# A change to a kernel

A Trainium2 kernel in raw Bass. Each change is traced through the code before it is run; then its result is given, and at the end why.

## The inputs

From the reference program:

~~~python
D_MODEL = 1024
BATCH = 1
SEQ = 512
DEPTH = 1
HEAD_DIM = 64
SWA_HEADS = 8
SWA_KV_HEADS = 2
SWA_WINDOW = 128
DSA_HEADS = 8
DSA_KV_RANK = 128
IDX_HEADS = 8
IDX_DIM = 64
IDX_TOPK_MAX = 256
DSA_QBLOCK = 128
REL_BUCKETS = 32
REL_MAX_DIST = 128
N_SELF_HEADS = SWA_HEADS + DSA_HEADS
MEM_LEN = 256
MEM_HEADS = 4
MEM_HEAD_DIM = D_MODEL // MEM_HEADS
D_FF = 4 * D_MODEL
DN_ALPHA = (2.0 * DEPTH) ** 0.25
DN_BETA = (8.0 * DEPTH) ** -0.25
LN_EPS = 1e-5
NEG_INF = -1e30
IN_SPLITS = (SWA_HEADS * HEAD_DIM,
             SWA_KV_HEADS * HEAD_DIM,
             SWA_KV_HEADS * HEAD_DIM,
             DSA_HEADS * HEAD_DIM,
             DSA_KV_RANK,
             IDX_HEADS * IDX_DIM,
             IDX_DIM,
             IDX_HEADS)
D_IN = sum(IN_SPLITS)
MIX_WIDTH = (SWA_HEADS + DSA_HEADS) * HEAD_DIM
DEPTH_2 = 2
NUM_MIXERS = 4
RMS_EPS = 1e-6
ROPE_THETA = 500000.0
ATTN_BLOCK = 128
SSM_D_INNER = 2 * D_MODEL
SSM_HEAD_DIM = 64
SSM_D_STATE = 128
SSM_N_GROUPS = 8
def setup_inputs(seed=0):
    out = dict(first_inputs(seed))
    for name, value in second_inputs(seed + 1).items():
        if name != "x":
            out[name + "_2"] = value
    return out
def setup_inputs(seed=0):
    import zlib
    import numpy as np
    out = dict(_drawn_inputs(seed))
    spreads = {}
    factors = {'ln_emb_b': 3.269,
     'b_in': 5.532,
     'swa_sinks': 8.0,
     'dsa_kv_norm_g': 7.299,
     'idx_k_ln_g': 5.038,
     'idx_k_ln_b': 8.0,
     'b_o': 4.535,
     'ln1_b': 3.667,
     'xa_bq': 8.0,
     'xa_bkv': 7.695,
     'xa_bo': 4.431,
     'ln2_b': 3.874,
     'b_up': 7.208,
     'b_down': 5.194,
     'ln3_b': 3.869,
     'final_norm_w_2': 2.852,
     'ssm_conv_b_2': 2.93,
     'ssm_D_2': 6.553,
     'ssm_norm_w_2': 3.889,
     'mla_q_norm_w_2': 8.0,
     'mla_kv_norm_w_2': 8.0}
    for name, (base, spread) in spreads.items():
        noise = np.random.default_rng([zlib.crc32(name.encode()), seed]).standard_normal(out[name].shape)
        drawn = base * np.exp(spread * noise) if base else spread * noise
        out[name] = __import__('jax').numpy.asarray(drawn.astype(out[name].dtype))
    for name, factor in factors.items():
        out[name] = (out[name] * factor).astype(out[name].dtype)
    return out
~~~

## The kernel

This version passes the check below. Parts that the changes do not touch are left out, as marked.

~~~python
import concourse.bass as bass
from concourse import mybir
from contextlib import ExitStack
from collections import deque
import numpy as np
F32 = mybir.dt.float32
F32R = mybir.dt.float32r
ACT = mybir.ActivationFunctionType
ALU = mybir.AluOpType
AX = mybir.AxisListType.X
T, D = 512, 1024
ALPHA = 2.0 ** 0.25
EPS1, EPS2 = 1e-5, 1e-6
NEG = -1e30
GONE = -3e38
UNIT = 2048
NRAW, NSPL = 3, 3
def _slab(w, cols):
    w = w[:, cols]
    k = w.shape[0] // 128
    return w.reshape(k, 128, w.shape[1]).transpose(1, 0, 2).reshape(128, -1)
def _pad(w, n):
    return np.concatenate([w, np.zeros((w.shape[0], n - w.shape[1]), w.dtype)], axis=1)
def weight_units():
    u = []
    def full(key, k, n, fn):
        u.append((key, k * n, fn))
    ar = np.arange
    qa, qb, cb, iq, ik = 0, 768, 1280, 1408, 1920
    for m in range(4):
        full("wk", 8, 256, lambda I, c=ar(256 * m, 256 * m + 256): _slab(I["xa_wkv"][0], c))
# ... lines 32 to 42 stand in the diff
        full("qb", 8, 256, lambda I, c=ar(qb + o, qb + o + 256): _slab(I["w_in"][0], c))
    def by_rows(key, name):
        for r in (0, 512):
            for o in (0, 512):
                full(key, 4, 512, lambda I, r=r, o=o: _slab(I[name][0][r:r + 512], ar(o, o + 512)))
    by_rows("wo", "w_o")
    for m in range(4):
        full("xq", 8, 256, lambda I, c=ar(256 * m, 256 * m + 256): _slab(I["xa_wq"][0], c))
    by_rows("xo", "xa_wo")
    def up(c):
        for m in range(4):
            full("up", 8, 256, lambda I, o=1024 * c + 256 * m: _slab(I["w_up"][0], ar(o, o + 256)))
    def down(c):
        if c == 3:
            for r in (3072, 3584):
                for o in (0, 512):
                    full("down", 4, 512, lambda I, r=r, o=o: _slab(I["w_down"][0][r:r + 512], ar(o, o + 512)))
            return
        for m in range(4):
            full("down", 8, 256,
                 lambda I, r=1024 * c, o=256 * m: _slab(I["w_down"][0][r:r + 1024], ar(o, o + 256)))
    up(0)
    for c in range(4):
        if c < 3:
            up(c + 1)
        down(c)
    def ssm_out(r, k):
        w = min(2048 // k // 256 * 256, 1024)
        for o in range(0, 1024, w):
            full("so", k, w, lambda I, o=o: _slab(I["ssm_out_w_2"][0][r:r + 128 * k], ar(o, o + w)))
    for g in range(8):
        for key, cols in [("xs", ar(2048 + 256 * g, 2304 + 256 * g)),
                          ("bc", np.concatenate([ar(4096 + 128 * g, 4224 + 128 * g), ar(5120 + 128 * g, 5248 + 128 * g)])),
                          ("z", ar(256 * g, 256 * g + 256))]:
            if g == 5 and key == "z":
                ssm_out(0, 8)
            full(key, 8, 256, lambda I, c=cols: _slab(I["ssm_in_w_2"][0], c))
            if g == 0 and key == "bc":
                full("dt", 8, 128, lambda I: _slab(_pad(I["ssm_in_w_2"][0], 6272), ar(6144, 6272)))
# ... lines 82 to 130 left out
NCOL = sum(n for _, n, _ in column_list())
# ... lines 132 to 134 left out
NROW = sum(n for _, n, _ in row_list())
# ... lines 136 to 163 left out
    def wait_ge(self, sem, n):
        if self.passed.get(sem.name, 0) < n:
            self.passed[sem.name] = n
            self.engine.wait_ge(sem, n)
class Order:
# ... lines 169 to 174 left out
    def add(self, step, signals, slots):
# ... lines 176 to 181 left out
        for what, key, how in slots:
# ... lines 183 to 185 left out
            else:
                i, _, pool = self.place[key]
# ... lines 188 to 192 left out
def program(nc, x, memT, wall, cols, rows, cst, hot, table, wuk, wuv, out, scr):
    ctx = ExitStack()
    with ctx:
# ... lines 196 to 202 left out
        def on(sem, *step, i=None):
            return S(sem), order.value(sem, step, i)
# ... lines 205 to 207 left out
        top = [base]
        def sb(name, shape, dt=F32, at=None):
            n = 4
            for s in shape[1:]:
                n *= s
            off = top[0] if at is None else at
            if at is None:
                top[0] += (n + 31) // 32 * 32
            assert off + n <= 229344, (name, off + n)
            return nc.alloc_sbuf_tensor_at(name, shape, dt, offset=off)
        raw = [sb(f"raw{i}", [128, UNIT]) for i in range(NRAW)]
        whi = [sb(f"whi{i}", [128, UNIT], F32R) for i in range(NSPL)]
        wlo = [sb(f"wlo{i}", [128, UNIT], F32R) for i in range(NSPL)]
        x_at = top[0]
        XH = sb("XH", [128, 8, T], F32R)
        XL = sb("XL", [128, 8, T], F32R)
        b_at = top[0]
        BH = sb("BH", [128, 8, T], F32R)
        BL = sb("BL", [128, 8, T], F32R)
        R = sb("R", [128, 8, T])
        C = sb("C", [128, NCOL])
        rw_at = top[0]
        RW = sb("RW", [128, NROW])
        kt_at = top[0]
        KT = sb("KT", [128, 5 * 128])
        ident, tri, stri, causal, flip = (KT[:, 128 * i:128 * i + 128] for i in range(5))
        on1k = sb("on1k", [128, 128])
        on256 = sb("on256", [128, 128])
        on1 = sb("on1", [128, 128])
        epst = sb("epst", [128, 2])
        tmps = [sb(f"tmp{i}", [128, T]) for i in range(4)]
        stat_at = top[0]
        rstd = sb("rstd", [128, T])
        LNS = sb("LNS", [128, 4, 24])
        top[0] = stat_at + 4096
        kv_at = top[0] = (top[0] + 127) // 128 * 128
        KM = sb("KM", [128, 8, 256])
        VM = sb("VM", [128, 2, D])
        pb = top[0]
        banks = [ctx.enter_context(nc.psum_tensor(f"ps{i}", [128, 512], F32)) for i in range(8)]
        BIAS = sb("BIAS", [128, 16, 256])
        HOT = sb("HOT", [33, 768 + 16], at=pb)
        RR = sb("RR", [8, 768], at=pb + 3200)
        BFL = sb("BFL", [128, 16, 256], at=pb + 16384)
        MEM = sb("MEM", [128, 8, 256], at=b_at)
        MH = sb("MH", [128, 8, 256], F32R, at=b_at + 8192)
        ML = sb("ML", [128, 8, 256], F32R, at=b_at + 16384)
        XTOK = [sb("XTA", [128, 2, D], at=pb + 8192), sb("XTB", [128, 2, D], at=b_at + 24576)]
        top[0] = pb + 16384
        QA = sb("QA", [128, 4, T])
        KA = sb("KA", [128, 2, T])
        VA = sb("VA", [128, 4, 128])
# ... lines 260 to 269 stand in the diff
        CBT = sb("CBT", [128, T], at=b_at + 24576)
        IKW = sb("IKW", [128, T], at=b_at + 26624)
        IKT = sb("IKT", [128, T], at=b_at + 24576)
        CK = sb("CK", [128, 4, 128], at=b_at + 26624)
        VAT = sb("VAT", [128, T], at=b_at + 28672)
        CT = sb("CT", [128, T], at=b_at + 30720)
        LG = [sb(f"LG{i}", [128, 4, T], at=x_at + 8192 * i) for i in range(3)]
        PT = sb("PT", [128, 4, T], at=x_at + 24576)
        OLAT = sb("OLAT", [128, 8, T], at=pb + 8192)
        WUK = sb("WUK", [128, 4, 128], at=stat_at)
        WUV = sb("WUV", [128, 8, 64], at=stat_at + 2048)
        top[0] = pb
        QX = sb("QX", [128, 8, T])
        PX = sb("PX", [128, 2, 4, 256])
        PXT = sb("PXT", [128, 4, T])
        mxx = sb("mxx", [128, 32])
        top[0] = kv_at
        B2H = sb("B2H", [128, 8, T], F32R)
        B2L = sb("B2L", [128, 8, T], F32R)
        top[0] = kv_at
        DT = sb("DT", [128, 4, 32])
        AA = sb("AA", [128, 4, 32])
        DTE = sb("DTE", [128, 4, 32])
        DEC = sb("DEC", [128, 4, 32])
        negA = sb("negA", [32, 1])
        XS = [sb(f"XS{i}", [128, 2, T]) for i in range(2)]
        BT = [sb(f"BT{i}", [128, T]) for i in range(2)]
        CTs = [sb(f"CTs{i}", [128, T]) for i in range(2)]
        ZS = [sb(f"ZS{i}", [128, 2, T]) for i in range(2)]
        XDT = [sb(f"XDT{i}", [128, 256]) for i in range(2)]
        XDE = [sb(f"XDE{i}", [128, 256]) for i in range(2)]
        BTK = [sb("BTK0", [128, 128], at=rw_at + 128), sb("BTK1", [128, 128])]
        CBM = [sb(f"CBM{i}", [128, 128]) for i in range(2)]
        IDR = sb("IDR", [32, 32], F32R, at=rw_at)
        ACH = sb("ACH", [32, T], F32R, at=stat_at)
        ACL = sb("ACL", [32, T], F32R, at=stat_at + 2048)
        ACUM = sb("ACUM", [128, 4, 32], at=kt_at + 2048)
        DTT = sb("DTT", [32, 6, T], at=top[0])
        ESG = sb("ESG", [128, 4, T])
# ... lines 309 to 311 left out
        top[0] = kv_at
# ... lines 313 to 316 left out
        QC = sb("QC", [128, 5, T], at=top[0])
# ... lines 318 to 325 left out
        pools = {"ps": banks, "tmp": tmps, "LG": LG, "QL": QLS, "mx": mxs, "mb": mbs, "XDT": XDT, "XDE": XDE,
                 "BTK": BTK, "CBM": CBM, "STT": STT, "GY": [GY], "PM": PM, "PMT": PMT, "mm": mms}
        def slot(*key):
            i, _, pool = order.place[key]
# ... lines 330 to 338 left out
        for name, n, _ in column_list():
# ... lines 340 to 345 left out
        for name, n, _ in row_list():
# ... lines 347 to 351 left out
        units = [(k, w) for k, w, _ in weight_units()]
        offs = [0]
        for _, w in units:
# ... lines 355 to 357 left out
        for i, (key, _) in enumerate(units):
# ... lines 359 to 363 left out
        DRAIN = {"wk": "a_km", "iq": "a_win", "cbik": "a_win", "qa": "a_win", "kv": "a_win", "qb": "a_win",
                 "wo": "d_res", "xo": "d_res", "down": "d_res", "so": "d_res", "mo": "d_res", "xq": "a_qx",
                 "up": "a_up", "xs": "d_cv", "bc": "d_cv", "z": "a_z", "dt": "a_dt", "mz": "a_mz"}
        EPOCH = {"iq": 0, "cbik": 0, "qa": 0, "kv": 0, "qb": 0, "xq": 1, "up": 2, "xs": "r0", "bc": "r0", "z": "r0",
# ... lines 368 to 382 left out
        def up_unit(c, u_):
            return place["up"][4 * c + u_]
        def down_unit(c, u_):
            return place["down"][4 * c + u_]
        def pj_slots(u, m, j, part):
            key, K, tiles, mode, _ = info[u]
# ... lines 389 to 472 left out
        def one(signal_n, key, pool, sem, at=0):
# ... lines 474 to 530 left out
        def scan1(g, c):
# ... lines 532 to 534 left out
            if c < 3:
                slots += [("open", ("st", g, c), "ps"), ("open", ("STT", g, c), "STT")]
                signals.update(p_st=1, d_st=2 if c else 1)
                slots += [("close", ("BTK", g, c), [("p_st", 0)]), ("close", ("XDE", g, c), [("p_st", 0)]),
                          ("close", ("st", g, c), [("d_st", 0)])]
# ... lines 540 to 580 left out
        def many(names, keys_sems, **signals):
            slots = [("open", k, "ps") for k, _ in keys_sems]
            return signals, slots + [("close", k, s) for k, s in keys_sems]
        SPEC = {
# ... lines 585 to 588 left out
            "st": lambda e, tb: ({"d_bn": 3}, []),
# ... lines 590 to 594 left out
            "rb1": lambda i: one({"p_fl": 1, "a_bias": 1}, ("fl", i), "ps", "a_bias"),
            "sq": squares,
            "rs": lambda e, j: ({"a_rs": 2}, [("close", ("var", e, j), [("a_rs", 1)])]),
            "nm": normed,
# ... lines 599 to 601 left out
            "bt0": lambda: ({"p_bt": 1, "d_bt": 21, "a_bt": 12},
# ... lines 603 to 629 left out
            "mv": lambda u_, j, part: ({"p_mv": 1, "a_vm": 1} if part else {},
                                       [("close", ("mv", u_, j), [("a_vm", 0)])] if part else [("open", ("mv", u_, j), "ps")]),
# ... lines 632 to 670 left out
        def emit(kind, *a):
            order.add((kind, *a), *SPEC[kind](*a))
        at = [0]
# ... lines 674 to 679 left out
        def project(key, tiles, K, meta=None):
            u = at[0]
            assert units[u][0] == key, (units[u], key)
            info[u] = (key, K, tiles, "all", meta)
            for m in range(tiles):
                emit("pj", u, m, None, 0)
                if K == 8:
                    yield
                    emit("pj", u, m, None, 1)
                yield
            unit_done()
# ... lines 691 to 716 left out
        def half_in(keys, metas=(None, None)):
            us = [at[0] + i for i in range(len(keys))]
            for u, key, meta in zip(us, keys, metas):
# ... lines 720 to 729 left out
        def run(*gens):
            for g in gens:
                for _ in g:
                    pass
        def chain(*gens):
            for g in gens:
                yield from g
        def weave(main, side, ratio=1.0):
            due, on_ = 0.0, True
            for _ in main:
# ... lines 740 to 744 left out
        def between(first_, norms, second=None):
            for _ in range(8):
                next(first_)
            weave(first_, norms[0], norms[2])
            if second is not None:
                for i in range(8):
                    next(second)
                    for _ in range(2 if i > 2 else 0):
# ... lines 753 to 757 left out
        def token_turn(e, second, halves_in):
            out_ = token_out(e)
            inner = e == "f"
            def go(g, n=1):
                for _ in range(n):
                    next(g, None)
            def norms(j, qs):
                for q in qs:
                    emit("nm", e, j, q)
            go(out_, 2)
            emit("st", e, 0)
# ... lines 769 to 771 left out
            emit("st", e, 1)
# ... lines 773 to 776 left out
            emit("st", e, 2)
            norms(0, (0, 1))
            if inner:
# ... lines 780 to 787 left out
                emit("st", e, 3)
                run(out_)
            else:
# ... lines 791 to 794 left out
                emit("st", e, 3)
# ... lines 796 to 799 left out
            emit("tp", e, 1)
            norms(1, (0, 1))
            if not inner:
                go(second)
            norms(1, (2, 3))
            if inner:
                for _ in range(halves_in - 5):
                    go(inside[1], 2)
                    go(second)
                run(inside[1])
            else:
                go(second, halves_in - 4)
                for j in range(2):
                    emit("al", e, j)
            run(second)
        def rms_norm(e, j):
            for q in range(5):
                emit("sq", e, j, q)
                yield
            emit("rs", e, j)
            yield
            for q in range(2):
                emit("nm", e, j, q)
                yield
            emit("nm", e, j, 2)
        def split_first():
            for u in range(NSPL):
                low[u] = "d_lo"
                emit("split", u)
        emit("init")
        emit("mem", 0)
        low.update({0: "d_lo", 1: "d_lo", 2: "g_lo"})
        emit("split", 0)
        emit("mem", 1)
        emit("split", 1)
        def values(us):
            for u_ in us:
                for j in range(2):
                    for part in range(2):
# ... lines 839 to 845 stand in the diff
        key_steps(2)
        emit("st", 0, 0)
        emit("ap", 0, 0)
        key_steps(2)
        emit("split", 2)
        emit("st", 0, 1)
        emit("ap", 0, 1)
        key_steps(4)
        emit("rb0")
        key_steps(1)
        emit("tp", 0, 0)
        emit("st", 0, 2)
        key_steps(2)
        emit("nm", 0, 0, 0)
        emit("ap", 0, 2)
        emit("nm", 0, 0, 1)
        key_steps(2)
        emit("st", 0, 3)
        emit("nm", 0, 0, 2)
        emit("ap", 0, 3)
        emit("nm", 0, 0, 3)
        key_steps(7)
        emit("tp", 0, 1)
# ... lines 869 to 882 stand in the diff
        def highest(n):
# ... lines 884 to 907 stand in the diff
        run(highest(3))
        run(main)
        emit("va")
        blocks = [("s", n) for n in range(4)] + [("d", n, g) for n in (1, 2, 3, 0) for g in range(2)]
        def block(i):
            return blocks[i] if 0 <= i < len(blocks) else ("", 0)
        def early_logits(i):
            w, n, *g = block(i)
            if w == "s":
                emit("sl", n, 0)
            elif w == "d":
                emit("dl", n, g[0])
        def late_logits(i):
            w, n, *g = block(i)
            if w == "s":
                emit("sl", n, 1)
        def exponentials(i, half):
            w, n, *g = block(i)
            if w == "s":
                emit("ex", "s", n, half, 0)
            elif w == "d":
                emit("ex", "d", n, g[0], half)
        def each(kind, i):
            w, n, *g = block(i)
            for g_ in (g if w != "s" else (1,) if kind == "rd" else range(2)):
                emit(kind, *((n, g_) if kind == "db" else (w, n, g_)))
        def queries(i):
            w, n, *g = block(i)
            if w == "d":
                emit("dq", n, g[0])
        def attention_values(i):
            w, n, *g = block(i)
            if w:
                emit("sv" if w == "s" else "do", n, *g)
        def scaled(i):
            w, n, *g = block(i)
            if w:
                emit("ss" if w == "s" else "ds", n, *g)
        beside = chain(*(project("wo", 4, 4) for _ in range(2)))
# ... lines 947 to 979 left out
        weave(chain(project("xq", 2, 8, 2), project("xq", 2, 8, 3), project("xo", 4, 4), project("xo", 4, 4)),
              zipped(cross(h) for h in range(4)), 0.8)
        def ff_up(c, u0=0):
            for u_ in range(u0, 4):
                yield from project("up", 2, 8, (c, u_))
        def ff_down(c, n=4):
            for u_ in range(n):
                yield from project("down", 2, 8, (c, u_))
# ... lines 988 to 993 left out
        run(project("down", 4, 4, (3, 0)), project("down", 4, 4, (3, 0)))
        def group_in(g):
            if g:
                yield from project("xs", 2, 8, g)
                yield from project("bc", 2, 8, g)
            else:
                yield from half_in(("xs", "bc"), (0, 0))
                yield from project("dt", 1, 8)
            yield from project("z", 2, 8, g)
# ... lines 1003 to 1020 left out
        def gated(g):
            return chain(*(emits(kind, g) for kind in ("g2", "g3", "g4")))
# ... lines 1023 to 1031 left out
        for g in range(1, 8):
            main = group_in(g)
            if g == 1:
                next(main)
                emit("dc0")
                for _ in range(2):
                    next(main)
                emit("dc1")
                next(main)
                group_end(0)
                weave(main, chain(pauses(4), scans(0)), 1.6)
            elif g == 5:
                beside = turn(4)
                weave(chain(project("xs", 2, 8, 5), project("bc", 2, 8, 5)), (next(beside) for _ in range(8)), 1.0)
                weave(chain(*(project("so", 2, 8, 0) for _ in range(4)), project("z", 2, 8, 5)), beside, 0.3)
            elif g == 7:
                weave(main, chain(turn(6), gated(6)), 1.1)
            else:
                weave(main, turn(g - 1), 1.0)
            group_end(g)
        weave(chain(*(project("so", 2, 6, 1) for _ in range(4))), chain(pauses(4), scans(7), gated(7)), 1.9)
        def latents_in():
            for i, _ in enumerate(half_in(("cq", "cq"))):
# ... lines 1055 to 1059 left out
        weave(project("cq", 2, 8), chain(emits("lt", 0), emits("lq", 3), emits("lq", 4)), 1.0)
        def gate_in(p):
            yield from project("mz", 2, 8, p)
            emit("zs", p)
        def pair_in(p):
            yield from project("uq", 3, 3, p)
# ... lines 1066 to 1091 left out
        def paced(main, steps, side, n, early=(0, 1, 2)):
            done = 0
            for i, _ in enumerate(main):
# ... lines 1095 to 1097 left out
        def mla_out(i):
            for _ in range(2):
                yield from project("mo", 4, 4, i)
# ... lines 1101 to 1103 left out
        for p in range(1, 8):
            before_ = [gate_in(p - 1)] if p > 1 else []
            if p in (3, 5, 7):
                paced(chain(*before_, mla_out((p - 3) // 2), pair_in(p)), 18, heads_of, 8)
            else:
                paced(chain(*before_, pair_in(p)), 10 if p > 1 else 6, heads_of, 8, (0, 1, 2) if p > 1 else (1, 3, 4))
        paced(chain(gate_in(7), project("mo", 8, 2, 3)), 12, heads_of, 10)
# ... lines 1111 to 1133 left out
        def x_low(e, j, k):
            if e in (0, 1, 2):
                return on("d_xl", "nm", e, j, k // 2, i=k % 2 + 1)
            q = (k + 1) // 3
            return on("d_xl", "nm", e, j, q, i=k + 1 - (0, 2, 5)[q])
        def x_high(e, j, k):
            if e in (0, 1, 2):
                return on("a_xh", "nm", e, j, k // 2, i=k % 2 + 1)
            return on("a_xh", "nm", e, j, k // 3, i=k % 3 + 1)
# ... lines 1143 to 1173 left out
        def tensor_program(e):
# ... lines 1175 to 1185 left out
            def right(u, k, j, lo):
                key, K, tiles, mode, meta = info[u]
                if key == "wk":
# ... lines 1189 to 1222 left out
            def pj(u, m, j, part):
# ... lines 1224 to 1226 left out
                o_ = o_[:, span(j)] if mode == "in" else o_[:, 0:256] if mode == "out" or key == "wk" else o_[:, :]
# ... lines 1228 to 1231 left out
                def product(w, lo, k):
                    x = right(u, k, j, lo)
                    return mm(o_, w[:, k, c], x if key == "wk" else x[:, span(j)], k == 0 and w is h and not lo,
# ... lines 1235 to 1255 left out
            def rb1(i):
# ... lines 1257 to 1308 left out
            def bt0():
# ... lines 1310 to 1317 left out
            def bt1():
                bi = taken(e, "bi1")
                e.wait_ge(*on("d_bt", "bt0", i=16))
# ... lines 1321 to 1324 left out
                e.wait_ge(*on("d_bt", "bt0"))
# ... lines 1326 to 1328 left out
            def ix(n, h):
# ... lines 1330 to 1333 left out
                e.wait_ge(*on("a_win", *last_part(first["iq"] + 1, 1, None)))
# ... lines 1335 to 1417 left out
            def mv(u_, j, part):
                u = place["wv"][u_]
                h, l = weights(u, 8)
                c = slice(128 * j, 128 * j + 128)
                o_ = (slot("mv", u_, j) if part else taken(e, "mv", u_, j))[:, 0:256]
# ... lines 1423 to 1505 left out
            def g1(g, c):
# ... lines 1507 to 1521 left out
                if c < 3:
                    o_ = taken(e, "st", g, c)
# ... lines 1524 to 1594 left out
            play(dict(pj=pj, to=to, tp=tp, rb0=rb0, rb1=rb1, sq=sq, bt0=bt0, bt1=bt1, ix=ix, va=va, sl=sl, dq=dq, dl=dl, tu=tu, rc=rc,
                      sv=sv, do=do, mv=mv, uv=uv, cs=cs, ct=ct, cv=cv, dc0=dc0, dc1=dc1, sx=sx, g0=g0, g1=g1, g3=g3, lt=lt,
                      kn=kn, vv=vv, qk=qk, pt=pt, pv=pv))
        def scalar_program(e):
# ... lines 1599 to 1629 left out
            def rb1(i):
                e.wait_ge(*on("p_fl", "rb1", i))
                act(BIAS[:, 2 * i:2 * i + 2, :], slot("fl", i)[:, :].rearrange("p (a b) -> p a b", a=2), ACT.Copy
                    ).then_inc(S("a_bias"), 1)
            def sq(ep, j, q):
                hs = span(j)
                for k in (2 * q, 2 * q + 1):
# ... lines 1637 to 1639 left out
                    if ep == "r0":
                        e.wait_ge(*on("d_n", "nm", "f", j, k // 2, i=k % 2 + 1))
# ... lines 1642 to 1649 left out
            def ap(ep, tb):
                mean, var, rs_, nm_ = (LNS[:, tb, 12 + i:13 + i] for i in range(4))
                step = ("ap", ep, tb)
                e.wait_ge(*on("d_bn", "st", ep, tb))
# ... lines 1654 to 1661 left out
            def nm(ep, j, q):
# ... lines 1663 to 1665 left out
                if ep in (0, 1, 2):
                    if ep in PREV:
                        e.wait_ge(*x_last(PREV[ep]))
                    for f in range(2):
                        k = 2 * q + f
                        e.wait_ge(*on("d_n", "nm", ep, j, q, i=f + 1))
                        act(XH[:, k, hs], R[:, k, hs], ACT.Copy).then_inc(S("a_xh"), 1)
                    return
                for k in range(3 * q, min(3 * q + 3, 8)):
                    e.wait_ge(*x_last(PREV[ep]))
                    e.wait_ge(*on("d_n", "nm", ep, j, q, i=k - 3 * q + 1))
# ... lines 1677 to 1684 left out
            def pj(u, m, j, part):
# ... lines 1686 to 1692 left out
                ps = bank[:, 0:256] if key == "wk" else bank[:, :]
                if key == "wk":
                    e.wait_ge(S("s_c"), 16)
                    act(KM[:, 2 * meta + m, :], ps, ACT.Identity, col("xa_bkv", 2 * meta + m)).then_inc(S("a_km"), 1)
                elif key in ("iq", "cbik", "qa", "qb"):
# ... lines 1698 to 1710 left out
                elif key == "up":
                    c, u_ = meta
                    k = 2 * u_ + m
# ... lines 1714 to 1730 left out
                elif key == "dt":
                    x, e_, u_, l_, q_, s_ = (DTT[:, i, :] for i in range(6))
                    step = ("pj", u, m, j, part)
                    act(x, ps[0:32, :], ACT.Identity, col("ssm_dt_bias_2")[0:32, :]).then_inc(S("a_dt"), 1)
                    act(u_, ps[0:32, :], ACT.Abs, col("ssm_dt_bias_2")[0:32, :]).then_inc(S("a_dt"), 1)
                    e.wait_ge(*on("a_dt", *step, i=2))
                    act(e_, u_, ACT.Exp, scale=-1.0).then_inc(S("a_dt"), 1)
                    e.wait_ge(*on("d_dt", *step, i=1))
                    act(l_, u_, ACT.Ln).then_inc(S("a_dt"), 1)
# ... lines 1740 to 1766 left out
            def bt0():
                bc, bi, buf, IKn = slot("bc"), slot("bi"), taken(e, "bt"), index_keys()
                for j in range(4):
                    e.wait_ge(*on("d_bt", "bt0", i=6))
                    act(buf[:, 64 * j:64 * j + 64], IKn[:, j, 0:64], ACT.Square, accum=st[:, 16 + j:17 + j]).then_inc(S("a_bt"), 1)
                e.wait_ge(*on("a_bt", "bt0", i=4))
                e.wait_ge(*on("g_on", "init"))
                act(st[:, 20:24], st[:, 16:20], ACT.Ln, epst[:, 0:1], 1.0 / 64).then_inc(S("a_bt"), 1)
                e.wait_ge(*on("a_bt", "bt0", i=5))
                act(st[:, 20:24], st[:, 20:24], ACT.Exp, scale=-0.5).then_inc(S("a_bt"), 1)
                for j in range(4):
                    c = slice(128 * j, 128 * j + 128)
                    act(buf[:, c], bc[:, c], ACT.Square, accum=st[:, j:j + 1]).then_inc(S("a_bt"), 1)
                e.wait_ge(*on("a_bt", "bt0", i=10))
                act(st[:, 4:8], st[:, 0:4], ACT.Ln, epst[:, 0:1], 1.0 / 128).then_inc(S("a_bt"), 1)
                e.wait_ge(*on("a_bt", "bt0", i=11))
                act(st[:, 4:8], st[:, 4:8], ACT.Exp, scale=-0.5).then_inc(S("a_bt"), 1)
            def bt1():
                e.wait_ge(*on("p_bt", "bt1", i=1))
                e.wait_ge(*on("d_bt", "bt0"))
# ... lines 1787 to 1835 left out
            def mv(u_, j, part):
                if part:
                    e.wait_ge(*on("p_mv", "mv", u_, j, part))
                    act(VM[:, j, 256 * u_:256 * u_ + 256], slot("mv", u_, j)[:, 0:256], ACT.Copy).then_inc(S("a_vm"), 1)
# ... lines 1840 to 1860 left out
            def dc1():
# ... lines 1862 to 1867 left out
                e.wait_ge(*on("d_xl", "nm", "r0", 1, 2))
# ... lines 1869 to 1961 left out
            play(dict(init=init, mem=mem, split=split, rb1=rb1, sq=sq, rs=rs, ap=ap, nm=nm, al=al, pj=pj, bt0=bt0, bt1=bt1, ix=ix, va=va,
                      ex=ex, tu=tu, rc=rc, ss=ss, dq=dq, mv=mv, uv=uv, ce=ce, ct=ct, cv=cv, dc1=dc1, sx=sx,
                      gate=gate, g0=g0, g2=g2, g3=g3, g4=g4, lq=lq, lt=lt, kn=kn, vv=vv, zs=zs, qk=qk, pt=pt, pv=pv))
        def vector_program(e):
# ... lines 1966 to 1992 left out
            def st_(ep, tb):
# ... lines 1994 to 1999 left out
                e.wait_ge(*on("d_bn", "st", ep, tb, i=2))
                nc.vector.bn_aggr(LNS[:, tb, 12:14], LNS[:, tb, 0:12]).then_inc(S("d_bn"), 1)
            def ap(ep, tb):
                mean, var, rs_, nm_ = (LNS[:, tb, 12 + i:13 + i] for i in range(4))
                e.wait_ge(*on("d_bn", "st", ep, tb))
# ... lines 2005 to 2008 left out
            def nm(ep, j, q):
                hs = span(j)
                if ep in (0, 1, 2, "f"):
# ... lines 2012 to 2017 left out
                    for f in range(2 if ep != "f" else 0):
                        k = 2 * q + f
                        e.wait_ge(*on("d_n", "nm", ep, j, q, i=f + 1))
                        e.wait_ge(*on("a_xh", "nm", ep, j, q, i=f + 1))
# ... lines 2022 to 2024 left out
                def low_part(k):
                    e.wait_ge(*on("a_xh", "nm", ep, j, k // 3, i=k % 3 + 1))
# ... lines 2027 to 2038 left out
            def pj(u, m, j, part):
# ... lines 2040 to 2043 left out
                if key in ("wo", "xo", "down", "so", "mo"):
# ... lines 2045 to 2051 left out
                    else:
                        e.wait_ge(*on("d_n", "nm", "r0" if key == "so" else "r1", 1, 2))
                    ps = slot("pj", u, m, j)
                    tt(R[:, k, hs], ps[:, 0:hs.stop - hs.start], R[:, k, hs], ALU.add).then_inc(S("d_res"), 1)
                elif key == "up":
                    c, u_ = meta
                    k = 2 * u_ + m
# ... lines 2059 to 2073 left out
                elif key == "dt":
                    x, e_, u_, l_, q_, s_ = (DTT[:, i, :] for i in range(6))
# ... lines 2076 to 2078 left out
                    ts(u_, e_, 1.0, None, ALU.add).then_inc(S("d_dt"), 1)
                    e.wait_ge(*on("a_dt", *step, i=4))
                    ts(u_, u_, 1.0, None, ALU.subtract).then_inc(S("d_dt"), 1)
                    own(2)
                    ts(s_, u_, 0.0, None, ALU.is_equal).then_inc(S("d_dt"), 1)
                    own(3)
                    tt(u_, u_, s_, ALU.add).then_inc(S("d_dt"), 1)
                    own(4)
                    nc.vector.reciprocal(q_, u_).then_inc(S("d_dt"), 1)
# ... lines 2088 to 2118 left out
            def bt0():
# ... lines 2120 to 2123 left out
                def own(i):
                    e.wait_ge(*on("d_bt", "bt0", i=i))
                e.wait_ge(*on("p_bt", "bt0"))
                nc.vector.tensor_reduce(st[:, 8:12], i3[:, :, 0:64], AX, ALU.add).then_inc(S("d_bt"), 1)
                own(1)
                ts(st[:, 12:16], st[:, 8:12], -1.0 / 64, None, ALU.mult).then_inc(S("d_bt"), 1)
                own(2)
                for j in range(4):
                    ts(IKn[:, j, 0:64], i3[:, j, 0:64], st[:, 12 + j:13 + j], None, ALU.add).then_inc(S("d_bt"), 1)
                ts(IW[:, :, :], i3[:, :, 64:72], 8.0 ** -0.5, None, ALU.mult).then_inc(S("d_bt"), 1)
                e.wait_ge(*on("a_bt", "bt0", i=6))
                for j in range(4):
                    stt(IKn[:, j, 0:64], IKn[:, j, 0:64], st[:, 20 + j:21 + j], row("idx_k_ln_g"), ALU.mult, ALU.mult
# ... lines 2137 to 2142 left out
                e.wait_ge(*on("a_bt", "bt0"))
                for j in range(4):
                    c = slice(128 * j, 128 * j + 128)
                    stt(CK[:, j, :], bc[:, c], st[:, 4 + j:5 + j], row("dsa_kv_norm_g"), ALU.mult, ALU.mult
                        ).then_inc(S("d_bt"), 1)
                e.wait_ge(*on("a_bt", "bt0"))
                cp(m8[:, 0:1], st[:, 0:1]).then_inc(S("d_bt"), 1)
            def ix(n, h):
# ... lines 2151 to 2154 left out
                if h == 0:
                    e.wait_ge(*on("d_bt", "bt0", i=7))
# ... lines 2157 to 2162 left out
                    tt(s[:, N - 128:N], s[:, N - 128:N], causal, ALU.add).then_inc(S("d_ix"), 1)
            def tk(n, q):
                s = SC[n - 1][:, :]
                if q == 0:
                    e.wait_ge(*on("d_ix", "ix", n, 7))
                for i in range(2):
                    if q or i:
                        e.wait_ge(*on("d_tk", "tk", n, q, i=2) if i else on("d_tk", "tk", n, q - 1))
                    nc.vector.max(m8[:, :], s).then_inc(S("d_tk"), 1)
                    e.wait_ge(*on("d_tk", "tk", n, q, i=2 * i + 1))
                    nc.vector.match_replace(s, m8[:, :], s, GONE).then_inc(S("d_tk"), 1)
                if q == 7:
                    e.wait_ge(*on("d_tk", "tk", n, q, i=4))
                    ts(s, s, -2e38, NEG, ALU.is_gt, ALU.mult).then_inc(S("d_tk"), 1)
            def softmax_band(L, small, n, g):
                step = ("sl", n, g)
                m, nm_, es = (small[:, 8 * i:8 * i + 8] for i in (0, 1, 3))
                e.wait_ge(*on("d_lg", *step))
                peak(m[:, 4 * g:4 * g + 4], L).then_inc(S("d_sm"), 1)
                if g:
                    sink = row("swa_sinks")
                    e.wait_ge(*on("d_sm", *step, i=1))
                    tt(m, m, sink, ALU.max).then_inc(S("d_sm"), 1)
                    e.wait_ge(*on("d_sm", *step, i=2))
                    ts(nm_, m, -1.0, None, ALU.mult).then_inc(S("d_sm"), 1)
                    stt(es, m, -1.0, sink, ALU.mult, ALU.add).then_inc(S("d_sm"), 1)
            def softmax(L, small, n, g):
                step = ("dl", n, g)
                m, nm_ = (small[:, 4 * i:4 * i + 4] for i in (0, 1))
                e.wait_ge(*on("d_lg", *step))
                peak(m, L).then_inc(S("d_sm"), 1)
                e.wait_ge(*on("d_sm", *step, i=1))
                ts(nm_, m, -1.0, None, ALU.mult).then_inc(S("d_sm"), 1)
            def sl(n, g):
                w = 256 if n else 128
                b0 = 0 if n else 128
                if g == 0:
                    taken(e, "LG", "s", n)
                small = slot("mb", n) if g else taken(e, "mb", n)
# ... lines 2202 to 2208 stand in the diff
                softmax_band(L, small, n, g)
            def dl(n, g):
                N = 128 * (n + 1)
                near = N - 256 if n else 0
                lg, small = taken(e, "LG", "d", n, g), taken(e, "mx", "d", n, g)
                L = lg[:, :, 0:N]
                nb = dsa_banks(n)
                for a in range(nb):
                    h = 4 * g + 4 // nb * a
                    ps = slot("dl", n, g, a)
                    e.wait_ge(*on("p_lg", "dl", n, g, i=a + 1))
                    if n == 0:
                        tt(L[:, 2 * a:2 * a + 2, :], ps[:, 0:256].rearrange("p (i s) -> p i s", i=2), BIAS[:, h:h + 2, 128:256],
                           ALU.add).then_inc(S("d_lg"), 1)
                    elif n == 1:
                        e.wait_ge(*on("g_db", "db", n, g, i=2 * a + 2))
                        tt(L[:, 2 * a:2 * a + 2, :], ps[:, :].rearrange("p (i s) -> p i s", i=2),
                           slot("db", n, g, a)[:, :].rearrange("p (i s) -> p i s", i=2), ALU.add).then_inc(S("d_lg"), 1)
                    else:
                        e.wait_ge(*on("d_tk", "tk", n, 7))
                        stt(L[:, a, 0:near], ps[:, 0:near], BIAS[:, h, 0:1], SC[n - 1][:, 0:near], ALU.add, ALU.add)
                        e.wait_ge(*on("g_db", "db", n, g, i=a + 1))
                        tt(L[:, a, near:N], ps[:, near:N], slot("db", n, g, a // 2)[:, 256 * (a % 2):256 * (a % 2) + 256], ALU.add).then_inc(S("d_lg"), 1)
                softmax(L, small, n, g)
            def tu(w, n, g):
                for j in range(key_blocks(w, n)):
                    if turner(w, g, j) == "a_tu":
                        continue
                    e.wait_ge(*on("p_tu", "tu", w, n, g, i=j + 1))
                    turn_free(e, w, n, g)
                    cp(PT[:, (2 * g if w == "s" else 0) + j, :], slot("tu", w, n, g, j)[:, :]).then_inc(S("d_tu"), 1)
            def rd(w, n, g):
                small = slot("mx", w, n, g) if w == "d" else slot("mb", n)
                sm, es = (small[:, 16:24], small[:, 24:32]) if w == "s" else (small[:, 8:12], None)
                e.wait_ge(*on("a_ex", "ex", w, n, g, 0 if w == "s" else 1))
                if w == "s":
                    tt(sm, sm, es, ALU.add).then_inc(S("d_rd"), 1)
                    e.wait_ge(*on("d_rd", "rd", w, n, g, i=1))
                nc.vector.reciprocal(sm, sm).then_inc(S("d_rd"), 1)
# ... lines 2248 to 2324 left out
            def g1(g, c):
                if c == 3:
                    return
                o_ = slot("st", g, c)
# ... lines 2329 to 2381 left out
                    e.wait_ge(*on("d_dv2", *step, i=2 * a + 1))
                    ts(pm[:, 0:N], pm[:, 0:N], sm[:, 3:4], None, ALU.mult).then_inc(S("d_dv2"), 1)
            def pt(p, n):
                pmt = taken(e, "PMT", p, 0, n)
                e.wait_ge(*on("p_pt", "pt", p, n, i=1))
                cp(pmt[:, 0:n + 1, :], slot("pt", p, 0, n)[:, 0:128 * n + 128].rearrange("p (j q) -> p j q", q=128)
                   ).then_inc(S("d_pt"), 1)
            def pv(p, n):
                if n < 3:
                    return
                e.wait_ge(*on("a_zs", "zs", p))
                for a in range(2):
                    k = (2 * p + a) % 4
                    buf = taken(e, "og", p, a)
                    e.wait_ge(*on("p_pv", "pv", p, n, i=a + 1))
                    tt(buf[:, :], slot("o", p, a)[:, :], ZM[p % 2][:, a, :], ALU.mult).then_inc(S("d_og"), 1)
                for a in range(2):
                    k = (2 * p + a) % 4
                    e.wait_ge(*on("a_oh", "pv", p, n, i=a + 1))
                    tt(BL[:, k, :], slot("og", p, a)[:, :], f32(BH[:, k, :]), ALU.subtract).then_inc(S("d_ol"), 1)
            play(dict(mem=mem, split=split, rb0=rb0, st=st_, ap=ap, nm=nm, pj=pj, bt0=bt0, ix=ix, tk=tk, sl=sl, dl=dl, rd=rd,
                      tu=tu, ss=ss, ds=ds, uv=uv, cs=cs, ce=ce, ct=ct, cv=cv, dc0=dc0, dc1=dc1, sx=sx, g0=g0, g1=g1,
                      g2=g2, g4=g4, lt=lt, qk=qk, pt=pt, pv=pv))
        def pool_program(e):
            tt = nc.gpsimd.tensor_tensor
            def init():
                for tile, v in ((on1k[:, :], 1.0 / 1024), (on256[:, :], 1.0 / 256), (on1[:, :], 1.0), (epst[:, 0:1], EPS1),
                                (epst[:, 1:2], EPS2)):
                    nc.gpsimd.memset(tile, v).then_inc(S("g_on"), 1)
            def split(u):
                if low[u] != "g_lo":
                    return
                n = piece(u)
                for i in range(pieces(u)):
                    e.wait_ge(*hi_of(u, n * i + n))
                    for half in range(2):
                        c = slice(n * i + n // 2 * half, n * i + n // 2 * (half + 1))
                        t = tt(wlo[u % NSPL][:, c], raw[u % NRAW][:, c], f32(whi[u % NSPL][:, c]), ALU.subtract)
                    t.then_inc(S("g_lo"), 1)
# ... lines 2421 to 2427 stand in the diff
                    tt(buf[:, 256 * i:256 * i + 256], BIAS[:, 4 * g + a, :], SC[n - 1][:, near:near + 256], ALU.add
                       ).then_inc(S("g_db"), 1)
            def ss(n):
                e.wait_ge(*on("a_ss", "ss", n))
                c = slice(128 * n, 128 * n + 128)
                tt(BL[:, 0:4, c], slot("ri", "s", n, 0)[:, :].rearrange("p (k q) -> p k q", k=4), f32(BH[:, 0:4, c]), ALU.subtract
                   ).then_inc(S("g_ss"), 1)
            def g0(g, c):
                hs = slice(4 * g, 4 * g + 4)
                cc = slice(128 * c, 128 * c + 128)
                if c < 3:
                    xde = taken(e, "XDE", g, c)
                    e.wait_ge(*on("d_xd", "g0", g, c))
                    tt(xde[:, :].rearrange("p (h d) -> p h d", h=4), slot("XDT", g, c)[:, :].rearrange("p (h d) -> p h d", h=4),
                       DTE[:, c, hs].unsqueeze(2).to_broadcast([128, 4, 64]), ALU.mult).then_inc(S("g_xe"), 1)
                if c:
                    ec = ECG[:, :, 128 * c - 128:128 * c]
                    e.wait_ge(*on("a_sx", "sx", g, 3))
                    e.wait_ge(*on("a_gate", "gate", g))
                    tt(ec, ec, CTs[g % 2][:, cc].unsqueeze(1).to_broadcast([128, 4, 128]), ALU.mult).then_inc(S("g_ec"), 1)
            play(dict(init=init, split=split, db=db, ss=ss, g0=g0))
        memory = memT.rearrange("(k p) t -> p k t", p=128)
        def sync_program(e):
            def load(u):
                if u < len(units):
                    if u >= NRAW:
                        e.wait_ge(*on("a_hi", "split", u - NRAW))
                        e.wait_ge(*on(low[u - NRAW], "split", u - NRAW))
                    n = units[u][1]
                    nc.sync.dma_start(raw[u % NRAW][:, 0:n], wall[:, offs[u]:offs[u] + n]).then_inc(S(f"s_raw{u % NRAW}"), 16)
            def init():
                half = UNIT // 2
                nc.sync.dma_start(MEM[:, 0:4, :], memory[:, 0:4, :]).then_inc(S("s_m0"), 16)
                nc.sync.dma_start(raw[0][:, 0:half], wall[:, 0:half]).then_inc(S("s_first"), 16)
                nc.sync.dma_start(raw[0][:, half:UNIT], wall[:, half:UNIT]).then_inc(S("s_raw0"), 16)
                nc.sync.dma_start(MEM[:, 4:8, :], memory[:, 4:8, :]).then_inc(S("s_m1"), 16)
                nc.sync.dma_start(C[:, :], cols).then_inc(S("s_c"), 16)
                load(1)
                tokens = x.rearrange("(b p) d -> p b d", p=128)
# ... lines 2467 to 2486 left out
            def wuk_():
                e.wait_ge(*on("d_xl", "nm", 0, 1, 3))
# ... lines 2489 to 2497 left out
            def nm(ep, j, q):
# ... lines 2499 to 2501 left out
                for k in range(3 * q, min(3 * q + 3, 8)):
                    e.wait_ge(*on("d_n", "nm", ep, j, q, i=k - 3 * q + 1))
                    nc.sync.dma_start(out[128 * k:128 * k + 128, hs], R[:, k, hs]).then_inc(S("s_out"), 16)
            play(dict(init=init, split=split, rb0=rb0, wuk=wuk_, g4=g4, nm=nm))
# ... lines 2506 to 2516 left out
        def _(e):
            sync_program(Lane(e))
        @block.tensor
        def _(e):
            tensor_program(Lane(e))
        @block.scalar
        def _(e):
            scalar_program(Lane(e))
        @block.vector
        def _(e):
            vector_program(Lane(e))
        @block.gpsimd
        def _(e):
            pool_program(Lane(e))
def kernel(**inputs):
    import concourse.bacc as _bacc
    from concourse.bass_utils import run_bass_kernel_spmd as _run
    I = {k: np.asarray(v) for k, v in inputs.items()}
    cst, hot = constants()
    rel = I["rel_bias"]
    arrays = {
        "x": np.ascontiguousarray(I["x"][0]),
        "memT": np.ascontiguousarray(I["mem"][0].T),
        "wall": np.concatenate([f(I) for _, _, f in weight_units()], axis=1),
        "cols": np.concatenate([f(I) for _, _, f in column_list()], axis=1),
        "rows": np.ascontiguousarray(np.broadcast_to(np.concatenate([f(I) for _, _, f in row_list()])[None], (128, NROW))),
# ... lines 2543 to 2555 left out
~~~

## The check

Each version is built for the chip and then run in the instruction-level simulator with its race detector on. The run must end, and the outputs must be finite and agree with the reference within bounds. A version can fail by a data race, a semaphore race, a deadlock, NaN or inf, wrong values, a read of memory that it has not written, or a refusal by the build. The simulator fills memory that was never written with NaN and refuses most reads of bytes that still belong to an earlier tile.

## Change 1, to the kernel above

~~~diff
--- before.py
+++ after.py
@@ -32,11 +32,11 @@
     def values(ms):
         for m in ms:
             full("wv", 8, 256, lambda I, c=ar(256 * m, 256 * m + 256): _slab(I["xa_wkv"][0], c))
-    values((4, 5))
+    values((4,))
     full("cbik", 8, 256, lambda I: _slab(_pad(I["w_in"][0], 2048), np.concatenate([ar(cb, cb + 128), ar(ik, ik + 128)])))
     for key, cols in [("iq", ar(iq, iq + 256)), ("iq", ar(iq + 256, iq + 512))]:
         full(key, 8, 256, lambda I, c=cols: _slab(I["w_in"][0], c))
-    values((6, 7))
+    values((5, 6, 7))
     for key, cols in [("qa", ar(qa, qa + 256)), ("qa", ar(qa + 256, qa + 512)), ("kv", ar(512, 768))]:
         full(key, 8, 256, lambda I, c=cols: _slab(I["w_in"][0], c))
     for o in (0, 256):
@@ -260,10 +260,11 @@
         SCB = sb("SCB", [128, 256 + 384 + 512])
         SC = [SCB[:, 0:256], SCB[:, 256:640], SCB[:, 640:1152]]
         IW = sb("IW", [128, 4, 8])
-        st = sb("st", [128, 64], at=kt_at + 2048)
-        m8 = sb("m8", [128, 8], at=kt_at + 2304)
+        st_at = top[0]
         mxs = [sb(f"mx{i}", [128, 16]) for i in range(3)]
-        mbs = [sb("mb0", [128, 32]), sb("mb1", [128, 32]), sb("mb2", [128, 32], at=kt_at + 2336)]
+        mbs = [sb("mb0", [128, 32]), sb("mb1", [128, 32]), sb("mb2", [128, 32], at=kt_at + 2048)]
+        st = sb("st", [128, 64], at=st_at)
+        m8 = sb("m8", [128, 8], at=st_at + 256)
         QLS = [sb("QL0", [128, 4, 128]), sb("QL1", [128, 4, 128], at=b_at + 28672)]
         IQ = sb("IQ", [128, 4, T], at=b_at)
         QB = sb("QB", [128, 4, T], at=b_at + 8192)
@@ -839,7 +840,7 @@
                         emit("mv", u_, j, part)
                         yield
                 unit_done()
-        keys = chain(*(project("wk", 2, 8, u_) for u_ in range(4)), values((0, 1)))
+        keys = chain(*(project("wk", 2, 8, u_) for u_ in range(4)), values((0,)))
         def key_steps(n):
             for _ in range(n):
                 next(keys, None)
@@ -869,14 +870,13 @@
         run(keys)
         index_in = half_in(("cbik", "iq"), (4, 0))
         for q in range(4):
+            emit("nm", 0, 1, q)
             next(index_in)
-            emit("nm", 0, 1, q)
-        for i in range(8):
+        for _ in range(9):
             next(index_in)
-            emit("rb1", i)
+        emit("bt0")
         run(index_in)
         emit("wuk")
-        emit("bt0")
         def index_scores(n, hs):
             for h in hs:
                 emit("ix", n, h)
@@ -884,24 +884,28 @@
             for q in range(8):
                 emit("tk", n, q)
                 yield
-        main = chain(project("iq", 2, 8, 2), values((2, 3)), project("qa", 2, 8, 6), project("qa", 2, 8, 8),
+        main = chain(project("iq", 2, 8, 2), values((1, 2, 3)), project("qa", 2, 8, 6), project("qa", 2, 8, 8),
                      project("kv", 2, 8), project("qb", 2, 8, 12), project("qb", 2, 8, 14))
         def main_steps(n):
             for _ in range(n):
                 next(main, None)
-        main_steps(4)
+        main_steps(3)
+        emit("rb1", 7)
         emit("bt1")
-        main_steps(3)
+        main_steps(2)
         index_scores(1, range(8))
         run(highest(1))
-        main_steps(9)
+        for i in range(7):
+            main_steps(1)
+            emit("rb1", i)
+        main_steps(2)
         index_scores(2, range(4))
-        main_steps(1)
+        main_steps(2)
         index_scores(2, range(4, 8))
         run(highest(2))
         for j in range(2):
             emit("al", 0, j)
-        main_steps(8)
+        main_steps(7)
         index_scores(3, range(4))
         main_steps(1)
         index_scores(3, range(4, 8))
@@ -2202,7 +2206,7 @@
                 L = logits("s", n, g)[:, :, 0:w]
                 for b in range(2):
                     e.wait_ge(*on("p_lg", "sl", n, g, i=b + 1))
-                    e.wait_ge(*on("a_bias", "rb1", 7))
+                    e.wait_ge(*on("a_bias", "rb1", 6))
                     e.wait_ge(*x_last(0))
                     stt(L[:, b:b + 3:2, :], slot("sl", n, g, b)[:, 0:2 * w].rearrange("p (a s) -> p a s", a=2), 0.125,
                         BIAS[:, 8 + 4 * g + b:8 + 4 * g + b + 3:2, b0:256], ALU.mult, ALU.add).then_inc(S("d_lg"), 1)
@@ -2421,7 +2425,7 @@
             def db(n, g):
                 near = 128 * n - 128
                 e.wait_ge(*on("d_tk", "tk", n, 7))
-                e.wait_ge(*on("a_bias", "rb1", 7))
+                e.wait_ge(*on("a_bias", "rb1", 6))
                 for a in range(4):
                     i = a % 2
                     buf = slot("db", n, g, a // 2) if i else taken(e, "db", n, g, a // 2)
~~~

### Trace

1. The hunks in order.
 - `weight_units`: `wv` units go from 2+2 to 1+3 around `cbik`/`iq`. This touches `wall` and the raw/whi/wlo rotation.
 - Allocation: `st` and `m8` leave `kt_at+2048`/`+2304` for `st_at`, the address of the mx/mb tiles. `mb2` moves to `kt_at+2048`.
 - `keys`: `values((0,))`.
 - `index_in`: `nm` comes before each `next`, nine nexts follow, then `bt0`. The eight `rb1` are gone from there.
 - `main`: `values((1, 2, 3))`, `rb1` 7 before `bt1`, `rb1` 0..6 after `highest(1)`, and new step counts.
 - Vector `sl` and Pool `db`: the `a_bias` wait names `rb1` 6.

2. Weight order. The list is wk 0-3, wv 4, cbik 5, iq 6-7, wv 8-10, qa 11-12, kv 13, qb 14-15. The old list had the same sixteen units, so `offs` and later indices stay. The program consumes wk x4, `values((0,))`, `half_in(("cbik","iq"))`, `project("iq")`, `values((1,2,3))`, qa, qa, kv, qb, qb. That is the same order, and `project` asserts the key of each unit it takes. `mv` takes its unit through `place["wv"][u_]`, so u_=1 reads unit 8, whose columns start at 256*5, the second V quarter. Closed.

3. Does any later `mv` read memory that has been overwritten? `MH` is at `b_at+8192` to 16384 and `ML` at 16384 to 24576. `IQ` fills only `b_at` to +8192 (4·512·4). `CBT`, `IKW`, `CK` and `IKT` start at +24576. `QB` at +8192 is written by the `qb` drains, which follow `values`. PE matmuls complete in order, so a drain that waits for a `qb` product also follows the `mv` reads. Closed.

4. Addresses. `BIAS` is `pb` to +16384, and `BFL` is +16384 to +32768 (16·256·4). From +16384: QA 8192, KA 4096, VA 2048, SCB 4608, IW 128, total 19072, so `st_at` = pb+35456. This is above the end of `BFL`, and `IW` at +35328 is above it too. `KT` is 2560 bytes and `flip` is its bytes 2048..2559, so the old `st` and `m8` lay in `flip`.

5. Why that matters: `bt0` now precedes `rb1`, and `rb1` needs `flip`. Does `bt0` or `tk` still write `flip`? The new `st` is 0..255 and `m8` is 256..287 relative to `st_at`. Neither touches KT. `mb2` does, at kt_at+2048..2175. Its first vector write is in `sl(2, 0)`. The emission order puts `sl(0, …)` earlier, and `sl` waits `e.wait_ge(*on("a_bias", "rb1", 6))` before its `stt`. Each `a_bias` act waited `p_fl`, so all flips were read. Closed by that wait.

6. New aliases: mx0 0..63, mx1 64..127, mx2 128..191, mb0 192..319, mb1 320..447. `st` columns 0..23 are bytes 0..95, under mx0 and mx1. `m8` lies in mb0 columns 16..23, which is the `sm` field.
 - `st`: the last scalar uses in `bt0` are behind vector's `e.wait_ge(*on("a_bt", "bt0"))`, and the last vector read is `cp(m8[:, 0:1], st[:, 0:1])`. The mx tiles are first written by `peak(m, L)` in `dl`, much later in the strict-FIFO vector queue, after many waits that depend on later vector work.
 - `m8`: `tk(3, 7)` waits `i=4`, the last `match_replace`, before its final `ts`. `run(highest(3))` precedes `blocks`. `sm` of mb0 comes from the scalar exponentials, which need the maxima that `softmax_band` signals on `d_sm`; the scalar lines of `ex` are left out. Vector reaches that `d_sm` only after the `d_tk` wait.
 Does `mb0` get used before `tk(3)`? `sl(0, 0)` is emitted only by `early_logits`, defined after `run(highest(3))`. Closed.

7. `cp` to `m8` followed by `max` into `m8` in `tk(1,0)`: same engine, with `d_ix` of `ix(1,7)` waited in between. That increment comes from a later vector instruction. Closed.

8. Step counting in `main`. A K=8 unit with two tiles gives four steps, and `values` gives four per unit. So iq 1-4, wv1 5-8, wv2 9-12, wv3 13-16, qa 17-24, kv 25-28, qb 29-36. Emission: steps 1-3, `rb1` 7, `bt1`, steps 4-5, `ix(1)`, `highest(1)`, steps 6..12 each followed by `rb1` 0..6, steps 13-14, `ix(2,0..3)`, steps 15-16, the rest of `ix(2)`, then 17-23.
 - `ix` on PE waits for the second iq unit, last tile. That is step 4, emitted before `ix(1)`. Closed.

9. Does anything overwrite `BFL` before the late `rb1`? `BFL` heads are 1024 bytes each. QA covers heads 0-7, KA 8-11, VA 12-13, SC[0] head 14, and SC[1] starts on head 15. `rb1(i)` writes `BIAS[:, 2 * i:2 * i + 2, :]`, so it handles heads 2i and 2i+1.
 - SC[0] and SC[1] are written from `ix(1)`/`ix(2)`. Only `rb1` 7 needs heads 14-15, and it is emitted before them. The index-score chain starts from PE products issued after `rb1` 7, and the Trainium skill's page on TensorE states that matmuls complete in program order.
 - QA is first drained at step 18 on, after `rb1` 6 at step 12. The scalar engine has already waited `p_fl` for it in its own FIFO. KA and VA come later. Closed; the 7-first order is exactly what the layout needs.

10. `BIAS` overlays `HOT`, `RR` and XTA (pb+8192..16383). `rb1` 7 now writes first, at +14336. XTA was read by the `tp` transposes, emitted earlier on PE. HOT and RR belong to `rb0`, also earlier; the DMA that fills `BFL` follows them. PE's `rb1` waits are in lines left out, so whether one of them keys on i=0 cannot be read.

11. Semaphore values. `on` resolves cumulative counts by step, and `rb1` 6 is last emitted. So `on("a_bias", "rb1", 6)` is 8, all biases. With the old name it would have been the first, value 1. Both printed users were changed. `dl` with n=0 reads `BIAS` without its own wait, but vector has already passed the `sl` wait. Pool `db` has the same wait, and also that of `d_tk`. Closed.

12. Is `bt0` too early for its inputs? It needs both `cbik` tiles in both halves. Nexts before it: 4+9 = 13, where the old code made 12 nexts that could not raise. With two units, two tiles, two halves and two parts there are 16 steps; first-half work takes eight, and `cbik`'s second half ends at 12. The body of `half_in` is left out in part, so this order is inferred. 13 fits, one step past. Splitting a pj accumulation around `bt0` or around `rb1` 7 (after step 3) is safe because each open slot owns its own bank.

13. `nm` before `next`: the norm is emitted before that projection step. The first four projection steps read half 0, already normalised, and second-half ones find their norms earlier in the order. No backward wait results.

14. Slots: `bc` and `bi` are held at most across a few steps, with two pj banks open beside them at `bt0`, out of eight. `VM` quarters still end with `mv` (3,1), so a wait on the last value keeps its meaning.

15. Weighing: every moved access meets an order that holds. The riskiest is `rb1` 0..6 reading `BFL` and `flip` after `bt0` and `tk` ran. It is closed by `st = sb("st", [128, 64], at=st_at)` and the `m8` line after it, together with the QA drains starting at step 18. What remains is the unseen bodies of `half_in` and PE `rb1`. The forecast is that the version passes.

Verdict before the run: it passes the check (chance of passing: 85 in 100).

### Result

The version passed the check. It also gave the right result on a Trainium2 chip.

## Why change 1 passed

A near version failed with a data race:

~~~text
RaceCondition: Single-core race (core 0)
READ(KT_65) without proper synchronization with prior op WRITE(st_92) which is DVE instruction #69, but this READ is only synchronized with DVE instructions through #64.
Prior Instruction I-13303 : DVE TensorReduce wait:S[p_bt]>=1 out=[dt.float32@st_92_set+8:[[64, 128], [1, 4]]] in=[dt.float32@ps3_set:[[512, 128], [128, 4], [1, 64]]] op=AluOpType.add axis=AxisListType.X  update:S[d_bt]++1
[cut]
~~~

From that version to this one:

~~~diff
--- before.py
+++ after.py
@@ -261,8 +261,9 @@
         SC = [SCB[:, 0:256], SCB[:, 256:640], SCB[:, 640:1152]]
         IW = sb("IW", [128, 4, 8])
-        st = sb("st", [128, 64], at=kt_at + 2048)
-        m8 = sb("m8", [128, 8], at=kt_at + 2304)
+        st_at = top[0]
         mxs = [sb(f"mx{i}", [128, 16]) for i in range(3)]
-        mbs = [sb("mb0", [128, 32]), sb("mb1", [128, 32]), sb("mb2", [128, 32], at=kt_at + 2336)]
+        mbs = [sb("mb0", [128, 32]), sb("mb1", [128, 32]), sb("mb2", [128, 32], at=kt_at + 2048)]
+        st = sb("st", [128, 64], at=st_at)
+        m8 = sb("m8", [128, 8], at=st_at + 256)
         QLS = [sb("QL0", [128, 4, 128]), sb("QL1", [128, 4, 128], at=b_at + 28672)]
         IQ = sb("IQ", [128, 4, T], at=b_at)
~~~

`rb1` needs `flip`, the last 128 columns of `KT`, at bytes 2048 to 2559. The base kernel placed `st` at `kt_at + 2048` and `m8` at `kt_at + 2304`, inside it. That was safe there because all eight `rb1` were emitted before `bt0`. PE issued the bias products first, and vector's `e.wait_ge(*on("p_bt", "bt0"))` stood before the first `st` write.

With `bt0` first, that order no longer protects `flip`. The near version keeps the old addresses. Its message names the `TensorReduce` into `st_92_set+8`, which is `nc.vector.tensor_reduce(st[:, 8:12], ...)` at bytes 2080 to 2095 of `KT`. The unsynchronised reader is of `KT_65`, likely PE in `rb1`. A wait there would not help, since the constants would already be overwritten.

`st = sb("st", [128, 64], at=st_at)` and the `m8` line after it move both out, to pb+35456 and pb+35712, past the end of `BFL` at pb+32768. Of `st`, `m8` and `mb2`, only `mb2` stays in `flip`. It is first written in `sl`, behind `e.wait_ge(*on("a_bias", "rb1", 6))`, the last bias step in the new order.

The rule comes from the code's addresses and the message: a tile laid over a constant may be written only after the constant's last reader.

The trace in hindsight. The forecast was right. Steps 4 and 5 decided it, by placing the old `st` and `m8` inside `flip` and closing the new `mb2` alias; step 15 named the same line.

Step 3 has a slip: "`CBT`, `IKW`, `CK` and `IKT` start at +24576". `IKW` and `CK` start at +26624; its conclusion holds, since `ML` ends at +24576.

Step 12 inferred the body of `half_in`. Step 14 on bank use, and the PE side of `rb1` in steps 9 and 10, also rested on left-out lines. The pass settles those doubts for this version in the simulator, and the chip gave the right result. Other recounts hold: 19072 bytes, `a_bias` value 8, and `rb1` 6 after step 12 with the first `qa` step at 17.

To carry over. When a step is moved ahead of another in a kernel with hand-placed overlays, list every scratch tile the moved step writes and check its bytes against constants the overtaken step still reads. When the last-emitted step changes, check that waits name the new last one.
